# A change to a kernel

A Trainium2 kernel in Tile for eight cores. Each change is traced through the code before it is run; then its result is given, and at the end why.

## The inputs

From the reference program:

~~~python
D_MODEL = 1024
BATCH = 1
SEQ = 1024
DEPTH = 1
CTX_LEN = 256
GRID_W = 64
CHUNK = 2 * GRID_W
ROWS_PER_CHUNK = CHUNK // GRID_W
D_SSM = D_MODEL // 2
SSM_GROUP = 16
N_SSM_GROUPS = D_SSM // SSM_GROUP
SSM_STATE = 64
D_SGU = D_MODEL // 2
N_SGU_GROUPS = 8
SGU_GROUP = D_SGU // N_SGU_GROUPS
D_IN = 2 * D_SSM + 3 * D_SGU + 2 * D_MODEL
DEEPNORM_ALPHA = (2.0 * DEPTH) ** 0.25
DEEPNORM_BETA = (8.0 * DEPTH) ** -0.25
LN_EPS = 1e-6
DT_MIN = 1e-3
DT_MAX = 1e-1
kernel_name = 'hybrid_s5_sgu_parallel_gated_prefix_dit'
~~~

The reference program's inputs, by name, type and shape, before any split over the cores:

~~~text
x: bfloat16 [1, 1024, 1024]
c: bfloat16 [1, 1024]
ctx: bfloat16 [1, 256, 1024]
c_ctx: bfloat16 [1024]
w_mod: bfloat16 [1, 1024, 3072]
b_mod: bfloat16 [1, 3072]
w_in: bfloat16 [1, 1024, 4608]
b_in: bfloat16 [1, 4608]
ssm_lam_re: bfloat16 [1, 2, 32, 64]
ssm_lam_im: bfloat16 [1, 2, 32, 64]
ssm_log_dt: bfloat16 [1, 2, 32]
ssm_b_re: bfloat16 [1, 2, 32, 64, 16]
ssm_b_im: bfloat16 [1, 2, 32, 64, 16]
ssm_c_re: bfloat16 [1, 2, 32, 16, 64]
ssm_c_im: bfloat16 [1, 2, 32, 16, 64]
ssm_d: bfloat16 [1, 512]
glu_w: bfloat16 [1, 512, 512]
glu_b: bfloat16 [1, 512]
sgu_ln_g: bfloat16 [1, 512]
sgu_ln_b: bfloat16 [1, 512]
sgu_w: bfloat16 [1, 8, 128, 128]
sgu_b: bfloat16 [1, 8, 128]
w_branch_a: bfloat16 [1, 512, 1024]
w_branch_b: bfloat16 [1, 512, 1024]
w_out: bfloat16 [1, 1024, 1024]
b_out: bfloat16 [1, 1024]
ln_g: bfloat16 [1, 1024]
ln_b: bfloat16 [1, 1024]
~~~

## The kernel

This version passes the check below.

~~~python
import math
from concourse import mybir
import concourse.bass as bass
import concourse.masks as masks
from concourse.replica_groups import get_cc_xor_peer_info
ALL = ("core_a", "core_b", "hbm")
ALPHA = 2.0 ** 0.25
EPS = 1e-6
MAGIC = 1.5 * 2.0 ** 23
TWO_PI = 6.283184
AF = mybir.ActivationFunctionType
OP = mybir.AluOpType
BF = mybir.dt.bfloat16
F32 = mybir.dt.float32
def input_shard_spec():
    return {
        "x": (None, ALL, None),
        "ctx": (None, ALL, None),
        "w_mod": (None, None, ALL),
        "b_mod": (None, ALL),
        "sgu_ln_g": (None, ALL),
        "sgu_ln_b": (None, ALL),
        "sgu_w": (None, ALL, None, None),
        "sgu_b": (None, ALL, None),
    }
def kernel(tc, ins, outs):
    nc = tc.nc
    V, S, P, T, SY = nc.vector, nc.scalar, nc.gpsimd, nc.tensor, nc.sync
    GRP = [list(range(8))]
    out = outs[0]
    with tc.sbuf_pool(name="sb", bufs=1) as sb, tc.psum_pool(name="ps", bufs=8) as pp:
        body(tc, ins, out, sb, pp)
def body(tc, ins, out, sb, pp):
    nc = tc.nc
    V, S, P, T, SY = nc.vector, nc.scalar, nc.gpsimd, nc.tensor, nc.sync
    GRP = [list(range(8))]
    cnt = [0]
    def t(shape, dt=BF):
        cnt[0] += 1
        return sb.tile(shape, dt, name=f"t{cnt[0]}")
    def ps():
        return pp.tile([128, 512], F32, name="bank")
    def psb():
        return pp.tile([128, 1024], BF, name="bank")
    modAll = t([128, 8, 6], F32)
    uR = t([128, 8, 80])
    hT = [t([128, 8, 2, 128]) for _ in range(4)]
    stA = t([128, 8, 48], F32)
    YB = t([128, 4, 128])
    ZG = t([128, 16, 128])
    GG = t([128, 4, 128])
    fin = t([128, 8, 1024])
    shared = [modAll[:], uR[:], *[h[:] for h in hT], stA[:], YB[:], ZG[:], GG[:], fin[:]]
    with tc.manual_schedule(), tc.collective(replica_groups=GRP, shared_outs=shared, sems=26) as cc:
        slots = list(cc.sems)
        def xchg(dst, src, **kw):
            recv = slots.pop()
            inc = cc.remote_dma_broadcast_einops(dst, src, remote_sem=recv, **kw)
            cc.wait_inc(recv, inc, acquire=[dst])
        x_sb = t([128, 1024])
        c_sb = t([32, 1024])
        c_nat = t([16, 128])
        wmod = t([128, 8, 384])
        bmod = t([1, 384])
        lam = t([8, 2, 2, 64]); ldt = t([128, 8])
        w_in = ins["w_in"][0].rearrange("(k p) n -> p k n", p=128)
        wu = t([128, 8, 512]); wz = t([128, 8, 512])
        B1 = t([128, 8, 16]); B2 = t([128, 8, 16])
        Cn = t([128, 192])
        rows = t([19, 128]); grow = t([8, 128]); obo = t([128, 1024])
        ogB = t([128, 1024]); obB = t([128, 1024])
        wv = t([128, 8, 192]); wg = t([128, 8, 256])
        bvrow = t([128, 192])
        sw_nat = t([128, 128])
        lng = t([128, 64]); lnb = t([128, 64])
        gluw = t([128, 4, 512])
        wo = t([128, 8, 1024])
        b_in = ins["b_in"][:, :]
        r8 = lambda a: a.rearrange("o (k p) -> (o k) p", p=128)
        dmy = t([1, 2], F32)
        V.memset(dmy[:], 0.0)
        wmv = ins["w_mod"][0].rearrange("(k p) n -> p k n", p=128)
        SY.dma_start(out=c_nat[0:8, :], in_=r8(ins["c"][:, :]))
        S.dma_start(out=c_nat[8:16, :], in_=ins["c_ctx"].rearrange("(k p) -> k p", p=128))
        SY.dma_start(out=wmod[:, 0:4], in_=wmv[:, 0:4])
        S.dma_start(out=c_sb[:], in_=ins["ctx"][0])
        SY.dma_start(out=x_sb[:], in_=ins["x"][0])
        S.dma_start(out=bmod[:], in_=ins["b_mod"][:, :])
        SY.dma_start(out=wmod[:, 4:8], in_=wmv[:, 4:8])
        S.activation(dmy[:, 0:1], dmy[:, 1:2], AF.Tanh)
        pid = SY.partition_id()
        own = lambda key, sfx: ins[key].rearrange("o d (j s) %s -> (o d j) s %s" % (sfx, sfx), s=8)[:, bass.ds(pid, 1)]
        SY.dma_start(out=ldt[:], in_=own("ssm_log_dt", "").rearrange("q s -> s q").broadcast_to([128, 8]))
        for i, key in enumerate(("ssm_lam_re", "ssm_lam_im")):
            SY.dma_start(out=lam[:, i], in_=own(key, "p").broadcast_to([8, 2, 64]))
        SY.dma_start(out=wu[:, 0:4], in_=w_in[:, 0:4, 0:512])
        SY.dma_start(out=B1[0:64], in_=own("ssm_b_re", "p c").rearrange("q s p c -> p (q s) c"))
        SY.dma_start(out=B1[64:128], in_=own("ssm_b_im", "p c").rearrange("q s p c -> p (q s) c"))
        SY.dma_start(out=Cn[:, 0:64], in_=own("ssm_c_re", "h p"))
        SY.dma_start(out=Cn[:, 64:128], in_=own("ssm_c_im", "h p"))
        SY.dma_start(out=rows[0:8, :], in_=r8(b_in[:, 0:1024]))
        idb = t([128, 128]); idf = t([128, 128], F32)
        masks.make_identity(nc, idf[:])
        warm = wz[:, 0, :]; V.memset(warm, 0.0)
        nhalf = t([128, 8], F32); V.memset(nhalf[:], -0.5)
        ones = t([1, 128]); V.memset(ones[:], 1.0)
        four = t([1, 128]); V.memset(four[:], 4.0)
        row0 = t([128, 128]); P.memset(row0[:], 0.0); P.memset(row0[0:1, :], 1.0)
        dg = t([128, 4, 16]); P.memset(dg[:], 0.0)
        sg = t([128, 1], F32); nsg = t([128, 1], F32)
        V.memset(sg[0:64, :], -1.0); V.memset(sg[64:128, :], 1.0)
        V.memset(nsg[0:64, :], 1.0); V.memset(nsg[64:128, :], -1.0)
        halfpi = t([128, 1], F32); V.memset(halfpi[:], math.pi / 2)
        n2pi = t([128, 1], F32)
        V.memset(n2pi[0:64, :], TWO_PI); V.memset(n2pi[64:128, :], -TWO_PI)
        sel = t([128, 2, 128])
        V.memset(sel[:], 0.0)
        V.tensor_copy(idb[:], idf[:])
        perm = t([128, 128])
        V.tensor_copy(perm[:, 0:64], idb[:, 64:128])
        V.tensor_copy(perm[:, 64:128], idb[:, 0:64])
        for b in range(2):
            V.tensor_copy(sel[:, b, :].rearrange("p (a b c) -> p a b c", b=2, c=16)[:, :, b, :], idb[:].rearrange("p (a b c) -> p a b c", b=2, c=16)[:, :, b, :])
        TT = t([128, 4, 144]); idr = t([128, 8, 16]); gr = [t([128, 4, 8, 16]) for _ in range(2)]
        OO = [t([128, 4, 24, 16]) for _ in range(2)]
        Mt = t([128, 97], F32)
        P.iota(Mt[:, 0:17], pattern=[[1, 17]], base=0, channel_multiplier=0, allow_small_or_imprecise_dtypes=True)
        P.iota(Mt[:, 17:97], pattern=[[16, 80]], base=0, channel_multiplier=0, allow_small_or_imprecise_dtypes=True)
        P.memset(OO[0][:, :, 0:7, :], 0.0)
        P.memset(OO[1][:, :, 17:24, :], 0.0)
        sel8 = t([8, 8, 128])
        P.tensor_copy(idr[:], idb[:, 0:16].unsqueeze(1).broadcast_to([128, 8, 16]))
        P.tensor_copy(sel8[:], idb[0:8, 0:8].unsqueeze(2).broadcast_to([8, 8, 128]))
        def dummies(n, src=None):
            pw = ps()
            for _ in range(n):
                if src is None:
                    T.matmul(pw[:], lhsT=wz[:, 0, 0:128], rhs=warm, start=True, stop=True)
                else:
                    T.matmul(pw[:, 0:384], lhsT=src[:, 0, 0:128], rhs=src[:, 0, :], start=True, stop=True)
        dummies(6)
        xh = t([128, 1024]); ysb = t([64, 16, 64]); ch = ysb[0:32].rearrange('p i c -> p (i c)'); cst = t([32, 4], F32)
        ct = t([16, 128], F32); cs = t([16, 128]); sc = t([128, 16])
        stx = t([128, 2, 6], F32); mvx = t([128, 2], F32); rx = t([128, 1], F32)
        dtb = t([128, 8], F32)
        S.activation(ct[:], c_nat[:], AF.Tanh, scale=0.5)
        V.scalar_tensor_tensor(ct[:], ct[:], 1.0, c_nat[:], OP.add, OP.mult)
        V.tensor_scalar(cs[:], ct[:], 0.5, None, OP.mult)
        pc = psb()
        T.transpose(pc[:, 0:16], cs[:], idb[0:16, 0:16])
        V.tensor_copy(sc[:], pc[:, 0:16])
        S.activation(ch, c_sb[:], AF.Identity, accum_out=cst[:, 0:1])
        V.bn_stats(stx[:, 0], x_sb[:, 0:512])
        V.tensor_scalar(cst[:, 1:2], cst[:, 0:1], -1.0 / 1024, None, OP.mult)
        S.activation(ch, c_sb[:], AF.Square, bias=cst[:, 1:2], accum_out=cst[:, 2:3])
        V.bn_stats(stx[:, 1], x_sb[:, 512:1024])
        V.bn_aggr(mvx[:], stx[:].rearrange("p a b -> p (a b)"))
        V.tensor_scalar(rx[:], mvx[:, 1:2], EPS, None, OP.add)
        P.tensor_tensor(rx[:], rx[:], nhalf[:, 0:1], OP.pow)
        S.activation(dtb[:], ldt[:], AF.Exp)
        pms = [ps() for _ in range(3)]
        for kh in range(2):
            for m in range(3):
                for k in range(4 * kh, 4 * kh + 4):
                    T.matmul(pms[m][:, 0:2], lhsT=wmod[:, k, m * 128:(m + 1) * 128], rhs=sc[:, k::8], start=(k == 0), stop=False)
        for m in range(3):
            T.matmul(pms[m][:, 0:2], lhsT=bmod[:, m * 128:(m + 1) * 128], rhs=ones[:, 0:2], start=False, stop=True)
        mod_s = t([128, 6], F32)
        for m in range(3):
            S.activation(mod_s[:, 2 * m:2 * m + 2], pms[m][:, 0:2], AF.Identity)
        pz = ps()
        for i in range(2):
            T.matmul(pz[:, 8 * i:8 * i + 8], lhsT=lam[:, i].rearrange("q a p -> q (a p)"), rhs=idb[0:8, 0:8], start=True, stop=True)
        zT = t([128, 4, 8], F32)
        zr, psi, lr, li = (zT[:, j, :] for j in range(4))
        rr = t([128, 8], F32)
        sh17 = [128, 8, 17]
        pa = t(sh17, F32); pb = t(sh17, F32); ex = t(sh17, F32); mag = t(sh17, F32)
        sn = t(sh17, F32); co = t(sh17, F32)
        den = t([128, 8], F32); tmp = t([128, 8], F32); tm2 = t([128, 8], F32); nr = t([128, 8], F32)
        fr = t([128, 8], F32); fi = t([128, 8], F32)
        mt17 = Mt[:, 0:17].unsqueeze(1).broadcast_to(sh17)
        V.tensor_scalar(cst[:, 2:3], cst[:, 2:3], 1.0 / 1024, EPS, OP.mult, OP.add)
        P.tensor_tensor(cst[:, 3:4], cst[:, 2:3], nhalf[0:32, 0:1], OP.pow)
        V.tensor_copy(zT[:, 2:4, :], pz[:, 0:16].rearrange("p (a b) -> p a b", a=2))
        V.tensor_tensor(zr, lr, dtb[:], OP.mult)
        V.tensor_scalar(xh[:], x_sb[:], mvx[:, 0:1], rx[:], OP.subtract, OP.mult)
        V.scalar_tensor_tensor(psi, li, 1.0 / (2 * math.pi), dtb[:], OP.mult, OP.mult)
        V.tensor_tensor(ex[:], zr.unsqueeze(2).broadcast_to(sh17), mt17, OP.mult)
        S.activation(mag[:], ex[:], AF.Exp)
        V.tensor_scalar(rr[:], psi, MAGIC, MAGIC, OP.add, OP.subtract)
        V.tensor_scalar(ch, c_sb[:], cst[:, 1:2], cst[:, 3:4], OP.add, OP.mult)
        V.tensor_tensor(psi, psi, rr[:], OP.subtract)
        pxt = [psb(), psb()]; pct = psb()
        pB = ps(); pC = psb()
        for k in range(8):
            T.transpose(pxt[k % 2][:, k // 2 * 128:k // 2 * 128 + 128], xh[:, k * 128:(k + 1) * 128], idb[:])
        for k in range(8):
            T.transpose(pct[:, k * 32:(k + 1) * 32], ch[:, k * 128:(k + 1) * 128], idb[0:32, 0:32])
        xchg(modAll[:], mod_s[:], repeat="R p f -> S p R f")
        modv = modAll[:].rearrange("p r (m v) -> p (r m) v", v=2)
        P.tensor_copy(wu[:, 4, 0:1], mod_s[:, 0:1])
        SY.dma_start(out=wu[:, 4:8], in_=w_in[:, 4:8, 0:512])
        P.tensor_copy(wv[:, 0, 0:1], mod_s[:, 0:1])
        P.tensor_copy(wv[:, 0, 64:65], mod_s[:, 0:1])
        P.tensor_copy(wv[:, 0, 128:129], mod_s[:, 0:1])
        for j in range(3):
            SY.dma_start(out=wv[:, :, 64 * j:64 * j + 64], in_=w_in[:, :, bass.ds(pid * 64 + 1024 + 512 * j, 64)])
        SY.dma_start(out=rows[15:19, :], in_=ins["ssm_d"][:, :].rearrange("o (j s c) -> (o j) s c", s=8, c=16)[:, bass.ds(pid, 1), :].broadcast_to([4, 8, 16]))
        SY.dma_start(out=rows[8:12, :], in_=r8(ins["glu_b"][:, :]))
        SY.dma_start(out=rows[12:14, :], in_=b_in[:, 2560:4608].rearrange("o (s j n) -> (o j) s n", s=8, j=2)[:, bass.ds(pid, 1), :])
        SY.dma_start(out=rows[14:15, :], in_=ins["sgu_b"][0])
        for j in range(3):
            SY.dma_start(out=bvrow[:, 64 * j:64 * j + 64], in_=b_in[:, bass.ds(pid * 64 + 1024 + 512 * j, 64)].broadcast_to([128, 64]))
        SY.dma_start(out=sw_nat[:], in_=ins["sgu_w"][0, 0])
        V.tensor_tensor(pa[:], psi.unsqueeze(2).broadcast_to(sh17), mt17, OP.mult)
        V.tensor_tensor(den[:], lr, lr, OP.mult)
        V.tensor_tensor(tmp[:], li, li, OP.mult)
        V.tensor_scalar(pb[:], pa[:], MAGIC, MAGIC, OP.add, OP.subtract)
        V.tensor_tensor(den[:], den[:], tmp[:], OP.add)
        V.tensor_tensor(pa[:], pa[:], pb[:], OP.subtract)
        V.reciprocal(den[:], den[:])
        sh80 = [128, 8, 80]
        fa = t(sh80, F32); fb = t(sh80, F32); dec = t(sh80, F32)
        P.tensor_tensor(fa[:], psi.unsqueeze(2).broadcast_to(sh80), Mt[:, 17:97].unsqueeze(1).broadcast_to(sh80), OP.mult)
        S.activation(sn[:], pa[:], AF.Sin, scale=TWO_PI)
        S.activation(pb[:], pa[:], AF.Abs)
        S.activation(co[:], pb[:], AF.Sin, scale=-TWO_PI, bias=halfpi[:])
        P.tensor_scalar(fb[:], fa[:], MAGIC, MAGIC, OP.add, OP.subtract)
        dummies(4)
        T.matmul(pB[:, 0:128], lhsT=perm[:], rhs=B1[:], start=True, stop=True)
        S.activation(Cn[:, 128:192], Cn[:, 0:64], AF.Identity)
        T.transpose(pC[:, 0:128], Cn[:, 0:128], idb[:])
        T.transpose(pC[:, 512:520], rows[0:8, :], idb[0:8, 0:8])
        T.transpose(pC[:, 128:256], Cn[:, 64:192], idb[:])
        pgt = ps()
        T.transpose(pgt[0:8, 0:128], modv[:, 16:24, 0], idf[:])
        Pr = t(sh17, F32); Pi = t(sh17, F32)
        ar, ai = Pr[:, :, 1], Pi[:, :, 1]
        sc1 = t([128, 8, 2], F32)
        Q4 = t([128, 4, 8, 16], F32)
        hx = t([128, 8, 160])
        cx1 = t([128, 8, 32])
        vec = t([128, 8], F32); vech = t([128, 8], F32)
        CC = t([128, 2, 8, 16])
        hd = lambda k: (hx[:, k, 0:128], pxt[k % 2][:, k // 2 * 128:k // 2 * 128 + 128])
        V.tensor_scalar(sc1[:], modv[:, 8:16, :], 1.0, None, OP.add)
        for k in (1, 3, 5):
            o, i_ = hd(k)
            S.activation(o, i_, AF.Identity, scale=sc1[:, k, 0:1], bias=modv[:, k, 0:1])
        S.activation(B2[:].rearrange("p q c -> p (q c)"), pB[:, 0:128], AF.Identity, scale=sg[:])
        S.activation(vec[:], pC[:, 512:520], AF.Identity)
        S.activation(CC[:, 0].rearrange("p q h -> p (q h)"), pC[:, 0:128], AF.Identity, scale=nsg[:])
        S.activation(CC[:, 1].rearrange("p q h -> p (q h)"), pC[:, 128:256], AF.Identity, scale=-1.0)
        S.activation(vech[:], pC[:, 512:520], AF.Identity, scale=0.5)
        S.activation(grow[:], pgt[0:8, 0:128], AF.Identity)
        V.tensor_tensor(cx1[:], pct[:, 0:256].rearrange("p (k t) -> p k t", k=8), sc1[:, :, 1:2].broadcast_to([128, 8, 32]), OP.mult)
        for n, k in enumerate((0, 2, 4, 6, 7)):
            o, i_ = hd(k)
            V.tensor_scalar(o, i_, sc1[:, k, 0:1], modv[:, k, 0:1], OP.mult, OP.add)
            if n == 0:
                V.tensor_tensor(hx[:, :, 128:160], cx1[:], modv[:, 0:8, 1:2].broadcast_to([128, 8, 32]), OP.add)
        V.tensor_tensor(Pr[:], mag[:], co[:], OP.mult)
        V.tensor_tensor(Pi[:], mag[:], sn[:], OP.mult)
        V.tensor_scalar(nr[:], ar, 1.0, None, OP.subtract)
        V.tensor_tensor(tmp[:], ai, li, OP.mult)
        V.tensor_tensor(fi[:], ai, lr, OP.mult)
        V.tensor_tensor(fr[:], nr[:], lr, OP.mult)
        V.tensor_tensor(tm2[:], nr[:], li, OP.mult)
        V.tensor_tensor(fr[:], fr[:], tmp[:], OP.add)
        V.tensor_tensor(fi[:], fi[:], tm2[:], OP.subtract)
        V.tensor_tensor(fr[:], fr[:], den[:], OP.mult)
        V.tensor_tensor(fi[:], fi[:], den[:], OP.mult)
        frb = fr[:].unsqueeze(2).broadcast_to([128, 8, 16]); fib = fi[:].unsqueeze(2).broadcast_to([128, 8, 16])
        Qr = t([128, 8, 16], F32); Qi = t([128, 8, 16], F32)
        V.tensor_tensor(Q4[:, 0], Pr[:, :, 0:16], frb, OP.mult)
        V.tensor_tensor(Q4[:, 1], Pi[:, :, 0:16], fib, OP.mult)
        V.tensor_tensor(Q4[:, 2], Pi[:, :, 0:16], frb, OP.mult)
        V.tensor_tensor(Qr[:], Q4[:, 0], Q4[:, 1], OP.subtract)
        V.tensor_tensor(Q4[:, 3], Pr[:, :, 0:16], fib, OP.mult)
        V.tensor_tensor(Qi[:], Q4[:, 2], Q4[:, 3], OP.add)
        GT = [t([128, 4, 16, 16]) for _ in range(2)]
        gx = t([128, 2, 2, 4, 17, 16]); gt2 = t([128, 4, 17, 16])
        gxo = wo[:].rearrange("p k n -> p (k n)")[:, 0:4352].rearrange("p (s i q e c) -> p s i q e c", s=2, i=2, q=4, e=17)
        def widen(ev, gx, s_, cr, ci, n):
            sh = [128, 4, n, 16]
            for i, c_ in enumerate((cr, ci)):
                o, i_ = gx[:, s_, i, :, 0:n, :], c_.unsqueeze(3).broadcast_to(sh)
                if ev is S:
                    S.activation(o, i_, AF.Identity)
                else:
                    ev.tensor_copy(o, i_)
        def outer(gx, s_, dst, w1, w2, n):
            sh = [128, 4, n, 16]
            V.tensor_tensor(dst, gx[:, s_, 0, :, 0:n, :], w1.unsqueeze(2).broadcast_to(sh), OP.mult)
            V.tensor_tensor(gt2[:, :, 0:n, :], gx[:, s_, 1, :, 0:n, :], w2.unsqueeze(2).broadcast_to(sh), OP.mult)
            V.tensor_tensor(dst, dst, gt2[:, :, 0:n, :], OP.add)
        qsl = [slice(0, 4), slice(4, 8)]
        rvG = [slice(15, None, -1), slice(0, 16)]
        rvO = [slice(0, 17), slice(16, None, -1)]
        ood = [OO[0][:, :, 7:24, :], OO[1][:, :, 0:17, :]]
        OF, OR = OO
        GL = t([128, 8, 2, 192])
        ut = t([128, 4, 2, 96])
        cosT = t(sh80); rotn = t(sh80)
        P.tensor_tensor(fa[:], fa[:], fb[:], OP.subtract)
        for a in range(2):
            xchg(hT[a][:], hx[:, 2 * a:2 * a + 2, 0:128], repeat="R p k t -> S p R k t")
        uo = t([128, 8, 4, 20])
        widen(P, gxo, 0, Pr[:, qsl[0], rvO[0]], Pi[:, qsl[0], rvO[0]], 17)
        for j in range(4):
            pu = ps()
            for k in range(8):
                T.matmul(pu[:, 0:160], lhsT=wu[:, k, 128 * j:128 * j + 128], rhs=hx[:, k, :], start=(k == 0), stop=(k == 7))
            for lo, n in ((0, 8), (8, 2)):
                src = pu[:, 16 * lo:16 * lo + 16 * n].rearrange("p (n a i) -> p i a n", a=2, i=8)
                dst = uo[:, :, j, 2 * lo:2 * lo + 2 * n].rearrange("p i (a n) -> p i a n", a=2)
                S.activation(dst, src, AF.Identity, bias=vec[:, j:j + 1])
        xchg(uR[:], uo[:].rearrange("p i j n -> p i (j n)"), rearrange="R (S c) i f -> S (i c) R f", sizes=dict(c=16))
        uRv = uR[:].rearrange("p r (j n) -> p j r n", j=4)
        for a in (2, 3):
            xchg(hT[a][:], hx[:, 2 * a:2 * a + 2, 0:128], repeat="R p k t -> S p R k t")
        wb = wu[:].rearrange("p (j a) n -> p j (a n)", a=2)
        P.tensor_copy(wz[:, 0, 0:4], uo[:, 7, 3, 0:4])
        SY.dma_start(out=wz[:], in_=w_in[:, :, 512:1024])
        SY.dma_start(out=wg[:], in_=w_in[:, :, bass.ds(pid * 256 + 2560, 256)])
        SY.dma_start(out=lng[:], in_=ins["sgu_ln_g"][:, :].broadcast_to([128, 64]))
        SY.dma_start(out=lnb[:], in_=ins["sgu_ln_b"][:, :].broadcast_to([128, 64]))
        wbv = ins["w_branch_b"][0].rearrange("(r j c) n -> j r c n", r=8, j=4)
        for j in range(4):
            SY.dma_start(out=wb[:, j, :], in_=wbv[j])
        def relayout():
            for a in range(2):
                S.activation(ut[:, :, a, 16:80].rearrange("p g (r n) -> p g r n", n=8), uRv[:, :, :, 8 * a:8 * a + 8], AF.Identity)
                for c0 in (0, 80):
                    S.activation(ut[:, :, a, c0:c0 + 16].rearrange("p g (r n) -> p g r n", n=2), uRv[:, :, :, 16 + 2 * a:18 + 2 * a], AF.Identity)
        def glt(d):
            pg = psb()
            for g in range(4):
                for a in range(2):
                    s_ = (g * 2 + a) * 128
                    T.transpose(pg[:, s_:s_ + 128], GT[d][:, g, 8 * a:8 * a + 8, :].rearrange("p i c -> p (i c)"), idb[:])
            pgv = pg[:].rearrange("p (g a s) -> p g a s", g=4, a=2)
            S.activation(GL[:, qsl[d], :, 0:128], pgv, AF.Identity)
            S.activation(GL[:, qsl[d], :, 128:192], pgv[:, :, :, 0:64], AF.Identity)
        widen(S, gx, 0, Qr[:, qsl[0], rvG[0]], Qi[:, qsl[0], rvG[0]], 16)
        S.activation(fb[:], fa[:], AF.Abs)
        S.activation(rotn[:], fa[:], AF.Sin, scale=n2pi[:])
        widen(P, gxo, 1, Pr[:, qsl[1], rvO[1]], Pi[:, qsl[1], rvO[1]], 17)
        widen(P, gx, 1, Qr[:, qsl[1], rvG[1]], Qi[:, qsl[1], rvG[1]], 16)
        outer(gx, 0, GT[0][:], B1[:, qsl[0], :], B2[:, qsl[0], :], 16)
        outer(gxo, 0, ood[0], CC[:, 0, qsl[0], :], CC[:, 1, qsl[0], :], 17)
        outer(gxo, 1, ood[1], CC[:, 0, qsl[1], :], CC[:, 1, qsl[1], :], 17)
        gB = t([128, 1024]); swT = t([128, 128])
        pgb = [ps(), ps()]
        for k in range(8):
            T.matmul(pgb[k // 4][:, 128 * (k % 4):128 * (k % 4) + 128], lhsT=sel8[:, k, :], rhs=grow[:], start=True, stop=True)
        dummies(12, wmod)
        pq = psb()
        T.transpose(pq[:, 0:128], sw_nat[:], idb[:])
        pws = [ps() for _ in range(4)]
        def sgu_in(kp, kh):
            for k2 in range(2):
                tk = 2 * kp + k2
                o = pws[kp][:, 192 * k2:192 * k2 + 192]
                for k in range(4 * kh, 4 * kh + 4):
                    T.matmul(o, lhsT=hT[k // 2][:, tk, k % 2, :], rhs=wv[:, k, :], start=(k == 0 and k2 == 0), stop=False)
                if kh == 1:
                    T.matmul(o, lhsT=row0[:], rhs=bvrow[:], start=False, stop=(k2 == 1))
        sgu_in(0, 0)
        sgu_in(1, 0)
        relayout()
        glt(0)
        outer(gx, 1, GT[1][:], B1[:, qsl[1], :], B2[:, qsl[1], :], 16)
        sgu_in(2, 0)
        sgu_in(3, 0)
        P.tensor_copy(dec[:], mag[:, :, 16:17].broadcast_to(sh80))
        P.memset(dec[:, :, 0:1], 0.0)
        wov = ins["w_out"][0].rearrange("(k p) n -> p k n", p=128)
        for q in (0,):
            SY.dma_start(out=wo[:, 2 * q:2 * q + 2], in_=wov[:, 2 * q:2 * q + 2])
        wst = t(sh80); wt2 = t(sh80); hp = t(sh80)
        HH = [t([128, 4, 64]) for _ in range(2)]
        h1 = wt2[:, :, 0:64]; h2 = t([128, 8, 64])
        pvs = [None, None]
        def states(d):
            pvs[d] = [ps(), ps()]
            for w_, off in ((0, 0), (1, 64)):
                for g in range(4):
                    for a in range(2):
                        rhs = ut[:, g, a, 0:80] if d == 0 else ut[:, g, a, 95:15:-1]
                        T.matmul(pvs[d][w_][:, 80 * g:80 * g + 80], lhsT=GL[:, 4 * d + g, a, off:off + 128], rhs=rhs, start=(a == 0), stop=(a == 1))
        prow2 = psb()
        T.transpose(prow2[:, 0:19], rows[:], idb[0:19, 0:19])
        vec2 = t([128, 19], F32); vech2 = t([128, 19], F32)
        S.activation(vec2[:], prow2[:, 0:19], AF.Identity)
        S.activation(vech2[:], prow2[:, 0:19], AF.Identity, scale=0.5)
        for hf in range(2):
            S.activation(gB[:, 512 * hf:512 * hf + 512], pgb[hf][:], AF.Identity, scale=0.25)
        S.activation(swT[:], pq[:, 0:128], AF.Identity)
        S.activation(cosT[:], fb[:], AF.Sin, scale=-TWO_PI, bias=halfpi[:])
        for g in range(4):
            P.tensor_scalar(dg[0:16, g, :], idb[0:16, 0:16], vec2[0:16, 15 + g:16 + g], None, OP.mult)
        guv = t([128, 8, 128]); uz = t([128, 8, 64]); tz = t([128, 8, 64])
        st = t([128, 8, 6], F32)
        z = t([128, 1024], F32)
        tg = t([128, 2, 1024])
        def sgu_act(kp):
            pv = pws[kp][:, 0:384].rearrange("p (k n) -> p k n", k=2)
            ks = slice(2 * kp, 2 * kp + 2)
            S.activation(guv[:, ks, :], pv[:, :, 0:128], AF.Gelu_apprx_tanh)
            S.activation(tz[:, ks, :], pv[:, :, 128:192], AF.Tanh, scale=0.5)
            S.activation(uz[:, ks, :], pv[:, :, 128:192], AF.Identity)
        def sgu_bn(kp):
            for k2 in range(2):
                V.bn_stats(st[:, 2 * kp + k2, :], guv[:, 2 * kp + k2, 64:128])
        def sgu_uz(kp):
            ks = slice(2 * kp, 2 * kp + 2)
            V.scalar_tensor_tensor(uz[:, ks, :], tz[:, ks, :], 1.0, uz[:, ks, :], OP.add, OP.mult)
            V.tensor_tensor(uz[:, ks, :], uz[:, ks, :], guv[:, ks, 0:64], OP.mult)
        def fold(q, e=V):
            for k in (2 * q, 2 * q + 1):
                e.tensor_tensor(wo[:, k, :], wo[:, k, :], gB[:], OP.mult)
        def gates(j, hf):
            pg = ps()
            for k in range(8):
                T.matmul(pg[:], lhsT=wg[:, k, 128 * j:128 * j + 128], rhs=hT[k // 2][:, 4 * hf:4 * hf + 4, k % 2, :], start=(k == 0), stop=(k == 7))
            S.activation(tg[:, j, 512 * hf:512 * hf + 512], pg[:], AF.Tanh, scale=0.5, bias=vech2[:, 12 + j:13 + j])
        KK = t([128, 4, 3, 128])
        g4 = lambda a: a.rearrange("p (g n) -> p g n", g=4)
        for d, e in ((0, 15), (1, 0)):
            P.tensor_copy(gr[d][:], GT[d][:, :, e, :].unsqueeze(2).broadcast_to([128, 4, 8, 16]))
        states(0)
        S.activation(dmy[:, 0:1], dmy[:, 1:2], AF.Gelu_apprx_tanh)
        for kp in range(4):
            sgu_in(kp, 1)
            sgu_act(kp)
        glt(1)
        fl = lambda a: a.rearrange("p a b -> p (a b)")
        def scan(d):
            qs = qsl[d]
            pvw = [pvs[d][w_][:, 0:320].rearrange("p (g n) -> p g n", g=4) for w_ in range(2)]
            V.tensor_tensor(wst[:, qs], pvw[0], cosT[:, qs], OP.mult)
            V.tensor_tensor(wt2[:, qs], pvw[1], rotn[:, qs], OP.mult)
            V.tensor_tensor(wst[:, qs], wst[:, qs], wt2[:, qs], OP.add)
            V.tensor_tensor_scan(fl(hp[:, qs]), fl(dec[:, qs]), fl(wst[:, qs]), 0.0, OP.mult, OP.add)
            P.tensor_tensor(h1[:, qs], hp[:, qs, 15:79], cosT[:, qs, 15:79], OP.mult)
        scan(0)
        pts = []
        for gp in range(2):
            pt_ = ps(); pts.append(pt_)
            for g2 in range(2):
                g = 2 * gp + g2
                o = pt_[:, 240 * g2:240 * g2 + 240]
                T.matmul(o, lhsT=gr[0][:, g], rhs=OF[:, g, 0:15, :], start=True, stop=False)
                T.matmul(o[:, 112:128], lhsT=idr[:], rhs=dg[:, g, :], start=False, stop=False)
                T.matmul(o[:, 0:128], lhsT=gr[1][:, g], rhs=OR[:, g, 9:17, :], start=False, stop=True)
            for a in range(4):
                i_ = pt_[32 * a:32 * a + 32, 0:480].rearrange("p (g n) -> p g n", g=2)[:, :, 96 - 32 * a:240 - 32 * a]
                if gp == 0:
                    V.tensor_copy(TT[32 * a:32 * a + 32, 0:2, :], i_)
                else:
                    S.activation(TT[32 * a:32 * a + 32, 2:4, :], i_, AF.Identity)
        pk0, pk1 = ps(), ps()
        for g in range(4):
            T.matmul(pk0[:, 128 * g:128 * g + 128], lhsT=GT[1][:, g, 0:8, :], rhs=OR[:, g, 8:16, :], start=True, stop=True)
        S.activation(KK[:, :, 0, :], g4(pk0[:]), AF.Identity)
        for g in range(4):
            T.matmul(pk1[:, 128 * g:128 * g + 128], lhsT=GT[0][:, g, 8:16, :], rhs=OF[:, g, 8:16, :], start=True, stop=True)
        S.activation(KK[:, :, 2, :], g4(pk1[:]), AF.Identity)
        def hh(d):
            ph_ = ps()
            qs = qsl[d]
            T.matmul(ph_[:, 0:256], lhsT=perm[:], rhs=hp[:, qs, 15:79], start=True, stop=True)
            V.tensor_tensor(h2[:, qs], ph_[:, 0:256].rearrange("p (g n) -> p g n", g=4), rotn[:, qs, 15:79], OP.mult)
            V.tensor_tensor(HH[d][:] if d == 0 else HH[d][:, :, ::-1], h1[:, qs], h2[:, qs], OP.subtract)
        for kp in range(4):
            sgu_bn(kp)
        xchg(stA[:], st[:].rearrange("p k s -> p (k s)"), repeat="R p f -> S p R f")
        P.tensor_copy(wo[:, 2, 0:2], st[:, 7, 0:2])
        states(1)
        scan(1)
        hh(0)
        gates(0, 0)
        pk2 = ps()
        for b in range(2):
            T.matmul(pk2[:], lhsT=sel[:, b, :], rhs=TT[:, :, 16 - 16 * b:144 - 16 * b], start=(b == 0), stop=(b == 1))
        S.activation(KK[:, :, 1, :], g4(pk2[:]), AF.Identity)
        hh(1)
        gates(0, 1)
        wa = gx[:].rearrange("p s i q e c -> p (s i q e c)")[:, 0:4096].rearrange("p (j n) -> p j n", j=4)
        wav = ins["w_branch_a"][0].rearrange("(j p) n -> p j n", p=128)
        for q in (1, 2, 3):
            SY.dma_start(out=wo[:, 2 * q:2 * q + 2], in_=wov[:, 2 * q:2 * q + 2])
        SY.dma_start(out=gluw[:], in_=ins["glu_w"][0].rearrange("(j p) n -> p j n", p=128))
        for j in range(2):
            SY.dma_start(out=wa[:, 2 * j:2 * j + 2], in_=wav[:, 2 * j:2 * j + 2])
        stv = stA[:].rearrange("p r (k s) -> p k r s", s=6)
        mvv = t([128, 8, 2], F32)
        for k in range(8):
            V.bn_aggr(mvv[:, k, :], stv[:, k])
        rv = t([128, 8], F32)
        V.tensor_scalar(rv[:], mvv[:, :, 1], EPS, None, OP.add)
        P.tensor_tensor(rv[:], rv[:], nhalf[:], OP.pow)
        for kp in range(4):
            sgu_uz(kp)
        S.activation(z[:], x_sb[:], AF.Identity, scale=ALPHA)
        g_sb = t([64, 1024])
        gv = g_sb[:].rearrange("p (n a i) -> p a i n", a=2, i=8)
        for gp in range(2):
            py = ps()
            for g2 in range(2):
                g = gp * 2 + g2
                o = py[0:64, 256 * g2:256 * g2 + 256]
                T.matmul(o, lhsT=ut[:, g, 0, 16:80], rhs=KK[:, g, 1:3, :], start=True, stop=False)
                T.matmul(o, lhsT=ut[:, g, 1, 16:80], rhs=KK[:, g, 0:2, :], start=False, stop=False)
                T.matmul(o, lhsT=HH[0][:, g, :], rhs=OF[:, g, 8:24, :], start=False, stop=False)
                T.matmul(o, lhsT=HH[1][:, g, :], rhs=OR[:, g, 0:16, :], start=False, stop=True)
            yo = ysb[:, :, 32 * gp:32 * gp + 32].rearrange("p i (g c) -> p g i c", g=2)
            yi = py[0:64, :].rearrange("p (g i c) -> p g i c", g=2, i=16)
            S.activation(yo, yi, AF.Identity)
        gates(1, 0)
        for a in range(2):
            pyt = psb()
            for i in range(8):
                T.transpose(pyt[0:64, 64 * i:64 * i + 64], ysb[:, 8 * a + i, :], idb[0:64, 0:64])
            S.activation(gv[:, a], pyt[0:64, 0:512].rearrange("p (i n) -> p i n", i=8), AF.Gelu_apprx_tanh)
        xchg(GG[:], g_sb[:], rearrange="R (j c) (S t) -> S (R c) j t", sizes=dict(c=16, S=8))
        vn = t([128, 8, 64])
        for k in range(8):
            V.tensor_scalar(vn[:, k, :], guv[:, k, 64:128], mvv[:, k, 0:1], rv[:, k:k + 1], OP.subtract, OP.mult)
        V.tensor_tensor(vn[:], vn[:], lng[:].unsqueeze(1).broadcast_to([128, 8, 64]), OP.mult)
        V.tensor_tensor(vn[:], vn[:], lnb[:].unsqueeze(1).broadcast_to([128, 8, 64]), OP.add)
        fold(0)
        P.tensor_copy(obo[0:64, 0:2], g_sb[:, 0:2])
        fold(3, P)
        SY.dma_start(out=obo[:], in_=ins["b_out"][:, :].broadcast_to([128, 1024]))
        SY.dma_start(out=ogB[:], in_=ins["ln_g"][:, :].broadcast_to([128, 1024]))
        SY.dma_start(out=obB[:], in_=ins["ln_b"][:, :].broadcast_to([128, 1024]))
        ya = t([128, 4, 128]); tz2 = t([128, 4, 128]); sz = t([128, 4, 128]); th = t([128, 4, 128])
        yb = t([128, 8, 64]); ybT = xh[0:64, :]
        pvm = ps()
        T.matmul(pvm[:], lhsT=swT[:], rhs=vn[:], start=True, stop=True)
        V.scalar_tensor_tensor(yb[:].rearrange("p k c -> p (k c)"), pvm[:], vec2[:, 14:15], uz[:].rearrange("p k c -> p (k c)"), OP.add, OP.mult)
        fold(1)
        fold(2)
        gates(1, 1)
        pyb = psb()
        for k in range(8):
            T.transpose(pyb[0:64, 128 * k:128 * k + 128], yb[:, k, :], idb[:])
        xchg(ZG[:], tg[:], rearrange="R p e (S t) -> S p (R e) t", sizes=dict(S=8))
        V.tensor_copy(ybT, pyb[0:64, :])
        xchg(YB[:], ybT, rearrange="R (j c) (S t) -> S (R c) j t", sizes=dict(c=16, S=8))
        V.scalar_tensor_tensor(obo[:], obo[:], 4.0, gB[:], OP.mult, OP.mult)
        P.tensor_tensor(z[:], z[:], obo[:], OP.add)
        pz2 = [ps() for _ in range(4)]
        for j in range(4):
            pj = pz2[j][:, 0:128]
            for k in range(8):
                T.matmul(pj, lhsT=wz[:, k, 128 * j:128 * j + 128], rhs=hx[:, k, 0:128], start=(k == 0), stop=(k == 7))
            S.activation(tz2[:, j, :], pj, AF.Tanh, scale=0.5, bias=vech[:, 4 + j:5 + j])
            V.tensor_scalar(sz[:, j, :], pj, vec[:, 4 + j:5 + j], None, OP.add)
        V.scalar_tensor_tensor(sz[:], tz2[:], 1.0, sz[:], OP.add, OP.mult)
        V.scalar_tensor_tensor(ya[:], GG[:], 0.5, sz[:], OP.mult, OP.mult)
        pgl = [ps() for _ in range(4)]
        for jo in range(4):
            pj = pgl[jo][:, 0:128]
            for j in range(4):
                T.matmul(pj, lhsT=gluw[:, j, 128 * jo:128 * jo + 128], rhs=GG[:, j, :], start=(j == 0), stop=(j == 3))
            S.activation(th[:, jo, :], pj, AF.Tanh, scale=0.5, bias=vech2[:, 8 + jo:9 + jo])
        for jo in range(4):
            V.scalar_tensor_tensor(ya[:, jo, :], th[:, jo, :], 1.0, ya[:, jo, :], OP.add, OP.mult)
        m4 = hx[:, :, 0:128]; ma = guv
        r4 = lambda a: a.rearrange("p (r t) -> p r t", r=4)
        for br, w_, y_, dst in ((1, wb, YB, ma), (0, wa, ya, m4)):
            for hf in range(2):
                hs = slice(4 * hf, 4 * hf + 4)
                pm_ = ps()
                for r in range(4):
                    for j in range(4):
                        T.matmul(pm_[:, 128 * r:128 * r + 128], lhsT=w_[:, j, 512 * hf + 128 * r:512 * hf + 128 * r + 128], rhs=y_[:, j, :], start=(j == 0), stop=(j == 3))
                V.scalar_tensor_tensor(dst[:, hs, :], ZG[:, 8 * br + 4 * hf:8 * br + 4 * hf + 4, :], 1.0, r4(pm_[:]), OP.add, OP.mult)
                if br == 0:
                    V.tensor_tensor(m4[:, hs, :], m4[:, hs, :], ma[:, hs, :], OP.add)
        st2 = t([128, 4, 6], F32)
        parts = [slice(256 * q, 256 * q + 256) for q in range(4)]
        pos = [ps()[:, 0:256] for _ in parts]
        def po_mm(q, k):
            T.matmul(pos[q], lhsT=m4[:, k, :], rhs=wo[:, k, parts[q]], start=(k == 0), stop=(k == 7))
        for k0_ in (0, 4):
            for q in (0, 1):
                for k in range(k0_, k0_ + 4):
                    po_mm(q, k)
        for q in (2, 3):
            for k in range(8):
                po_mm(q, k)
        for q in range(5):
            if q < 4:
                V.tensor_tensor(z[:, parts[q]], pos[q], z[:, parts[q]], OP.add)
            if q > 0:
                V.bn_stats(st2[:, q - 1], z[:, parts[q - 1]])
        mvz = t([128, 2], F32); rz = t([128, 1], F32)
        V.bn_aggr(mvz[:], st2[:].rearrange("p a b -> p (a b)"))
        V.tensor_scalar(rz[:], mvz[:, 1:2], EPS, None, OP.add)
        P.tensor_tensor(rz[:], rz[:], nhalf[:, 0:1], OP.pow)
        o_sb = xh
        fslots = [[slots.pop() for _ in range(8)] for _ in range(2)]
        for hf in range(2):
            sl = slice(512 * hf, 512 * hf + 512)
            V.scalar_tensor_tensor(z[:, sl], z[:, sl], mvz[:, 0:1], ogB[:, sl], OP.subtract, OP.mult)
            V.scalar_tensor_tensor(o_sb[:, sl], z[:, sl], rz[:], obB[:, sl], OP.mult, OP.add)
        for arm in tc.SwitchCoreId([mybir.EngineType.Pool], n=128):
            me = arm.logical % 8
            p = get_cc_xor_peer_info(arm.logical, me)
            for hf in range(2):
                sl = slice(512 * hf, 512 * hf + 512)
                if me == 0:
                    continue
                cc.remote_dma(fin[:, me, sl], o_sb[:, sl], remote_sem=fslots[hf][me], pid=p.peer_pid, routing_id=p.peer_routing_id, dma_engine_mask=p.peer_dma_mask)
            if me == 0:
                for hf in range(2):
                    for x_ in range(1, 8):
                        q = get_cc_xor_peer_info(arm.logical, x_)
                        cc.wait_inc(fslots[hf][x_], bin(q.peer_dma_mask).count("1"), acquire=[fin[:, x_, 512 * hf:512 * hf + 512]])
        with tc.If(nc.partition_id() == 0):
            for hf in range(2):
                sl = slice(512 * hf, 512 * hf + 512)
                for r in range(8):
                    (SY if r % 2 == 0 else S).dma_start(out=out[0, 128 * r:128 * r + 128, sl], in_=fin[:, r, sl] if r else o_sb[:, sl])
~~~

## The check

Each version is built for the chip and then run in the instruction-level simulator with its race detector on. The run must end, and the outputs must be finite and agree with the reference within bounds. A version can fail by a data race, a semaphore race, a deadlock, NaN or inf, wrong values, a read of memory that it has not written, or a refusal by the build. The simulator fills memory that was never written with NaN and refuses most reads of bytes that still belong to an earlier tile. Tile gives a tile its slot at its first write; tiles of one tag take their slots in the order in which the code first writes them, while other ready work may be reordered; a deadlock over slots is found when the kernel is built.

## Change 1, to the kernel above

~~~diff
--- before.py
+++ after.py
@@ -535,8 +535,6 @@
         P.tensor_copy(obo[0:64, 0:2], g_sb[:, 0:2])
         fold(3, P)
         SY.dma_start(out=obo[:], in_=ins["b_out"][:, :].broadcast_to([128, 1024]))
-        SY.dma_start(out=ogB[:], in_=ins["ln_g"][:, :].broadcast_to([128, 1024]))
-        SY.dma_start(out=obB[:], in_=ins["ln_b"][:, :].broadcast_to([128, 1024]))
         ya = t([128, 4, 128]); tz2 = t([128, 4, 128]); sz = t([128, 4, 128]); th = t([128, 4, 128])
         yb = t([128, 8, 64]); ybT = xh[0:64, :]
         pvm = ps()
@@ -551,6 +549,9 @@
         xchg(ZG[:], tg[:], rearrange="R p e (S t) -> S p (R e) t", sizes=dict(S=8))
         V.tensor_copy(ybT, pyb[0:64, :])
         xchg(YB[:], ybT, rearrange="R (j c) (S t) -> S (R c) j t", sizes=dict(c=16, S=8))
+        P.tensor_copy(ogB[0:64, 0:2], ybT[:, 0:2])
+        SY.dma_start(out=ogB[:], in_=ins["ln_g"][:, :].broadcast_to([128, 1024]))
+        SY.dma_start(out=obB[:], in_=ins["ln_b"][:, :].broadcast_to([128, 1024]))
         V.scalar_tensor_tensor(obo[:], obo[:], 4.0, gB[:], OP.mult, OP.mult)
         P.tensor_tensor(z[:], z[:], obo[:], OP.add)
         pz2 = [ps() for _ in range(4)]
@@ -601,8 +602,7 @@
                 V.bn_stats(st2[:, q - 1], z[:, parts[q - 1]])
         mvz = t([128, 2], F32); rz = t([128, 1], F32)
         V.bn_aggr(mvz[:], st2[:].rearrange("p a b -> p (a b)"))
-        V.tensor_scalar(rz[:], mvz[:, 1:2], EPS, None, OP.add)
-        P.tensor_tensor(rz[:], rz[:], nhalf[:, 0:1], OP.pow)
+        P.tensor_scalar(rz[:], mvz[:, 1:2], EPS, -0.5, OP.add, OP.pow)
         o_sb = xh
         fslots = [[slots.pop() for _ in range(8)] for _ in range(2)]
         for hf in range(2):
~~~

### Trace

1. The diff in order.
 - Hunk 1 removes the two `SY.dma_start` loads of `ogB` and `obB` (bf16, [128, 1024], own single-buffer names) after the `obo` load.
 - Hunk 2 puts the loads after `xchg(YB[:], ybT, ...)` and adds `P.tensor_copy(ogB[0:64, 0:2], ybT[:, 0:2])` before them.
 - Hunk 3 replaces the V add and the P `tensor_tensor` pow on `rz` with one `P.tensor_scalar(rz[:], mvz[:, 1:2], EPS, -0.5, OP.add, OP.pow)`.
 - No PSUM tile, exchange, semaphore slot or allocation call changes.

2. Who reads `ogB` and `obB` between the old and new places? Their only readers are in the last loop: `V.scalar_tensor_tensor(z[:, sl], z[:, sl], mvz[:, 0:1], ogB[:, sl], ...)` and the next line with `obB[:, sl]`. Both come far after the new loads. For hf=0 the columns are 0..511 and for hf=1 512..1023; each load fills all 128 rows and 1024 columns. So every byte read is loaded, under the same name.

3. The added copy: operands. `ybT = xh[0:64, :]`, so the input is [64, 2] bf16 in SBUF, partitions 0..63. The output `ogB[0:64, 0:2]` has the same shape, dtype and partitions. The Trainium skill's GPSIMD page only forbids PSUM to this engine; neither operand is there. Each Q7 core reads and writes its own partitions.

4. Are the bytes of `ybT` written first? `V.tensor_copy(ybT, pyb[0:64, :])` covers 64 rows by 1024 columns, and it precedes the copy by two lines. This is a V to P edge through a tile, which the tile access history orders. The earlier `xh` content, the normalised x, was last read by the `pxt` transposes; that hazard belongs to the V copy and is unaltered.

5. Can the copy race with the exchange? The YB exchange reads `ybT` as its source and the copy also reads it; two reads do not conflict. The next writer of those bytes is `o_sb = xh` in the last loop. `V.scalar_tensor_tensor(o_sb[:, sl], ...)` at hf=0 covers columns 0..1, so it is a write after P's read. It also depends on `rz`, which P produces later in its own queue, and the tracked access to `xh` adds the edge. No unordered pair is left.

6. Copy then load of `ogB`: the load overwrites rows 0..63, columns 0..1, which P wrote. Could the copy land late and leave YB values in the gain? Both are accesses of one tile, so the DMA waits on P's completion. The final contents are `ln_g` everywhere. `obB` has no such gate; it just stands behind `ogB` on SY and has no earlier writer, so none is needed.

7. Deadlock on the queues? SY now stops at the `ogB` load until P has copied, P until V has copied `pyb`, V until the T transposes of `yb`. Those need `uz`, `vn`, `swT`, `lng`, `lnb`, all with loads earlier on SY. `obo` too is issued before the gate, so `V.scalar_tensor_tensor(obo[:], ...)` is not behind it. After the gate SY carries only `obB` and the output stores. The `z` add on P comes after the copy, and nothing the copy needs depends on it. If the exchange's wait sits on P, it is satisfied by the peers' sends, issued before this copy on every core. The body of the exchange helper's wait is not printed, but no cycle through the new lines appears.

8. Hunk 3, values. `mvz[:, 1:2]` is the variance, fp32 [128, 1], from `V.bn_aggr`. op0 adds 1e-6, op1 raises to -0.5: (var + EPS)^-0.5, the same as before. The order is not reversed; the old pow had `rz` as base and `nhalf` as exponent. Variance plus EPS is positive, so no NaN arises.

9. Is it legal on Pool? Two-immediate `P.tensor_scalar(fb[:], fa[:], MAGIC, MAGIC, OP.add, OP.subtract)` shows the form, and `OP.pow` appears on P through `tensor_tensor`. The combination, pow as the second scalar operation, has no printed precedent, and the Trainium skill does not say whether it is accepted. All operands are SBUF fp32, so no memory rule is broken. This remains the one residual doubt.

10. Ordering for `rz`: `rz` now has one writer, P, after `bn_aggr` on V, and one consumer, V's `rz[:]` scalar. Both edges are cross-engine and tracked. `nhalf` loses one reader only and keeps its others.

11. Weighing: no race, stale read or cycle was found. The riskiest new access is P's write into `ogB` ahead of the load; it is closed by `SY.dma_start(out=ogB[:], ...)`, which overwrites all of it in tracked order. A build refusal of the pow form is the remaining possibility, with little to support it. The forecast is a pass.

Verdict before the run: it passes the check (chance of passing: 88 in 100).

### Result

The version was refused by the build.

~~~text
AssertionError: tensor_scalar on nc.gpsimd: op0=add and op1=pow must each be one of bypass, add, subtract, mult, max, min, is_equal, is_gt, is_ge, is_le, is_lt, the Pool engine's TENSOR_SCALAR op set (neuron-cc: NCC_IXCG966 "Instruction engine check failed (Pool)"; a bit-vector op pair is a Vector-engine-only form there, NCC_IBIR766). not_equal and the bit-vector ops run on nc.vector.tensor_scalar; divide, pow, mod and abs_max on neither engine's tensor_scalar
~~~

## Trying a fix

Step 9 of the trace left this open as its one residual doubt. The message settles it: `tensor_scalar on nc.gpsimd` with `op0=add and op1=pow`, where pow is outside the Pool op set and on neither engine's `tensor_scalar`. The only such call is the new `rz` line. A repair can add EPS with an allowed operation and raise to -0.5 through `P.tensor_tensor` with `nhalf`, as `rv` does. Keeping the add on P preserves the move off V.

~~~diff
--- before.py
+++ after.py
@@ -603,5 +603,6 @@
         mvz = t([128, 2], F32); rz = t([128, 1], F32)
         V.bn_aggr(mvz[:], st2[:].rearrange("p a b -> p (a b)"))
-        P.tensor_scalar(rz[:], mvz[:, 1:2], EPS, -0.5, OP.add, OP.pow)
+        P.tensor_scalar(rz[:], mvz[:, 1:2], EPS, None, OP.add)
+        P.tensor_tensor(rz[:], rz[:], nhalf[:, 0:1], OP.pow)
         o_sb = xh
         fslots = [[slots.pop() for _ in range(8)] for _ in range(2)]
~~~

The add is in the set that the message lists, and `P.tensor_tensor` with `OP.pow` on `rz` stood in the passing kernel, so the refusal should go. Both instructions write `rz` and the second reads it, on the same partitions of one engine, and Tile tracks the pair. The remaining risk is the moved loads behind the gate copy, which the build had not yet reached in the simulator; the trace's steps 4 to 7 find them ordered. No tile or slot is added. Chance of passing: 88 in 100.

The patched version passed the check.

The pass confirms that the build accepts the add alone on P and the power through `P.tensor_tensor`, and that the version agrees with the reference; the patched version was not run on a chip. The patch cures the fault for the check. It gives up the fusion of add and power into one instruction but keeps the add on P. The moved loads and the gate copy passed with it.

## Why change 1 failed

The rule comes from the message: the op set belongs to the instruction on its engine and is checked when the kernel is built, so no value, shape or schedule matters. Naming V in that line would not have made it legal. Before the change the power stood in a `tensor_tensor`, with its exponent read from the tensor that `V.memset(nhalf[:], -0.5)` filled, and the build accepted that form.

On a chip. The build refuses this version, so no program exists and nothing reaches a chip.

The trace in hindsight. Step 9 named the risk but weighed it too low. It set `P.tensor_scalar(fb[:], fa[:], MAGIC, MAGIC, OP.add, OP.subtract)` beside a pow in `tensor_tensor`, and neither shows that `tensor_scalar` takes a pow. Step 11 then called a refusal a possibility "with little to support it".

The printed code gave support. Each time the kernel needs a -0.5 power, for `rx`, `cst`, `rv` and `rz`, it adds EPS in a V `tensor_scalar` and takes the power with a P `tensor_tensor` against `nhalf`, a tensor that exists only to hold the exponent. Every Pool `tensor_scalar` in the kernel before the change uses only add, subtract or mult. That pattern is a strong hint, not proof.

Step 8's arithmetic is right but has no bearing on the refusal. Step 7 left open whether the exchange's wait sits on P; by default `cc.wait_inc` executes nothing and holds no engine. The pass of the patched version agrees with steps 4 to 7 on the gate copy and the moved loads.

To carry over. When a change puts an operation into another instruction or onto another engine, check each operation against the op set of that instruction on that engine: a pow accepted in `tensor_tensor` does not show that `tensor_scalar` takes it.
